# A change to a kernel

A Trainium2 kernel in Tile. Each change is traced through the code before it is run; then its result is given, and at the end why.

## The inputs

From the reference program:

~~~python
D_MODEL = 1024
BATCH = 1
SEQ = 512
DEPTH = 2
D_BRANCH = 512
M_HEADS = 4
M_HEAD_DIM = D_BRANCH // M_HEADS
M_CHUNK = 64
M_CONV = 4
R_BLOCKS = 8
R_BLOCK_DIM = D_BRANCH // R_BLOCKS
R_CONV = 4
R_C = 8.0
A_HEADS = 8
A_HEAD_DIM = D_BRANCH // A_HEADS
IDX_HEADS = 8
IDX_DIM = 64
TOPK_MAX = 256
Q_BLOCK = 128
ROPE_THETA = 10000.0
D_FF = 3 * D_MODEL
FFN_CONV = 3
EPS = 1e-6
IN_SPLITS = (
    2 * D_BRANCH,
    D_BRANCH,
    D_BRANCH,
    M_HEADS,
    M_HEADS,
    D_BRANCH,
    D_BRANCH,
    D_BRANCH,
    D_BRANCH,
    D_BRANCH,
    IDX_HEADS * IDX_DIM,
    IDX_DIM,
    IDX_HEADS,
    3 * D_MODEL,
)
N_IN = sum(IN_SPLITS)
CHUNK = 64
D_RWKV = D_MODEL // 2
HEAD_SIZE = 64
N_HEADS = D_RWKV // HEAD_SIZE
D_DECAY_LORA = max(32, int(round(1.8 * D_MODEL ** 0.5 / 32)) * 32)
D_AAA_LORA = max(32, int(round(1.8 * D_MODEL ** 0.5 / 32)) * 32)
D_MV_LORA = max(32, int(round(0.7 * D_MODEL ** 0.5 / 32)) * 32)
D_POOL = D_MODEL // 2
N_MOD = 6 * D_MODEL
def setup_inputs(seed=0):
    out = dict(first_inputs(seed))
    for name, value in second_inputs(seed + 1).items():
        if name != "x":
            out[name + "_2"] = value
    return out
def setup_inputs(seed=0):
    import zlib
    import numpy as np
    out = dict(_drawn_inputs(seed))
    spreads = {}
    factors = {'mlstm_conv_b': 5.5,
     'mlstm_i_bias': 64.0,
     'mlstm_norm': 5.305,
     'rglru_b_a': 44.713,
     'rglru_b_x': 23.775,
     'ffn_conv_b': 3.239,
     'norm_final': 2.729,
     'v_down_2': 2.987,
     'mu_v_2': 7.021,
     'w_up_2': 8.0,
     'a0_2': 8.0,
     'v0_2': 64.0,
     'v_up_2': 2.956,
     'k_k_2': 15.22,
     'k_a_2': 4.192,
     'lnx_g_2': 10.987,
     'lnx_b_2': 60.595,
     'pool_scale_2': 9.388,
     'norm_ffn': 4.118,
     'norm2_g_2': 3.491}
    for name, (base, spread) in spreads.items():
        noise = np.random.default_rng([zlib.crc32(name.encode()), seed]).standard_normal(out[name].shape)
        drawn = base * np.exp(spread * noise) if base else spread * noise
        out[name] = __import__('jax').numpy.asarray(drawn.astype(out[name].dtype))
    for name, factor in factors.items():
        out[name] = (out[name] * factor).astype(out[name].dtype)
    return out
~~~

## The kernel

This version passes the check below. Parts that the changes do not touch are left out, as marked.

~~~python
from contextlib import ExitStack, contextmanager
import ml_dtypes
import numpy as np
import concourse.bass as bass
import concourse.tile as tile
from concourse import mybir
from concourse._compat import with_exitstack
F32 = mybir.dt.float32
BF16 = mybir.dt.bfloat16
F32R = mybir.dt.float32r
I32 = mybir.dt.int32
ACTF = mybir.ActivationFunctionType
# ... lines 13 to 26 left out
RWC = 64
PW = (2, 4, 8, 16)
EXP_HALF = 0.6065306597126334
# ... lines 30 to 61 left out
UNITS = weight_units()
# ... lines 63 to 129 left out
def pack(inp):
    inp = {k: np.asarray(v) for k, v in inp.items()}
    W = {}
# ... lines 133 to 264 left out
def kernel_body(ctx: ExitStack, tc: tile.TileContext, aps: dict, out: bass.AP, taps=None, stop=None,
                           start=None):
    nc = tc.nc
    V, A, G, T = nc.vector, nc.scalar, nc.gpsimd, nc.tensor
# ... lines 269 to 287 left out
    def U(name, tag, shape=(128, 512), dt=F32):
        return cur[tag][0].tile(list(shape), dt, name=name, tag="u" + tag)
    def SM(name, n, bufs=4):
        return sp.tile([128, n], F32, name=name, tag=name, bufs=bufs)
    def MX(name, tag="lin", banks=1):
        return cur[tag][0].tile([128, banks * 512], F32, name=name, tag="p" + tag)
# ... lines 294 to 324 left out
    def C(n, lo=0, hi=None):
        k, a, b = CST[n]
        return cst[k][:, a + lo:(b if hi is None else a + hi)]
# ... lines 328 to 332 left out
    def split(src, nm, tag, scale=1.0, ltag=None):
# ... lines 334 to 343 left out
    def wunit(key, g, tag=None, sub=None):
        sub = sub or V.tensor_tensor
        i = UIDX[key, g]
        _, _, kt, n = UNITS[i]
# ... lines 348 to 368 left out
    later = []
# ... lines 370 to 385 left out
        for _ in lin_steps(*a, **k):
# ... lines 387 to 464 left out
        yield from lin_steps(key, 4, hs, ev, first=first, fine=fine)
# ... lines 466 to 471 left out
    def rsqrt(v, n, nm):
        y = SM(nm + "y", n)
        t = SM(nm + "t", n)
        V.tensor_scalar(y.bitcast(I32), v.bitcast(I32), -0.5, float(0x5F3759DF), op0=ALU.mult, op1=ALU.add)
        for _ in range(3):
            V.tensor_mul(t, y, y)
            V.scalar_tensor_tensor(t, t, -0.5, v, op0=ALU.mult, op1=ALU.mult)
            V.scalar_tensor_tensor(y, t, 1.5, y, op0=ALU.add, op1=ALU.mult)
        return y
    def square(k, sl=ALL, g=None, last=False):
        for acc, sc in ((sums[0], 1.0),) + (((sums[1], g[:, k:k + 1]),) if g is not None else ()):
# ... lines 483 to 485 left out
            sq = U("sq", "v")
            A.activation(sq[:, sl], x[k][:, sl], ACTF.Square, scale=sc)
            if not last and (k < 4 or acc is sums[0] and k < 7 and sl is HALVES[1]):
                G.tensor_tensor(acc[:, sl], acc[:, sl], sq[:, sl], op=ALU.add)
            else:
                V.tensor_add(acc[:, sl], acc[:, sl], sq[:, sl])
    def bcast(r, dst, sl):
# ... lines 493 to 495 left out
        R = MX("R", first_of("pb", "ch", "nm"))
        T.matmul(R[:, sl], C("ones"), dg, start=True, stop=True)
        A.copy(dst[:, sl], R[:, sl])
    def rms_finish(sl, twice=False):
        ms = MX("ms", first_of("pb", "ch", "nm"))
        with behind() if newest else ExitStack():
            for t in range(4 if twice else 2):
                o = sl.start + t % 2 * 128
                mm = T.matmul(ms[:, t:t + 1], sums[t // 2][:, o:o + 128], C("ones", 0, 1), start=True, stop=True)
        newest[:] = [mm.ins]
        n = 4 if twice else 2
        v = SM("rmsv", 4, 2)[:, :n]
# ... lines 508 to 511 left out
        r = rsqrt(v, n, "rms")
# ... lines 513 to 519 left out
    def normed(g, shift=None):
        hs = [(U("hH", "h", dt=F32R), U("hL", "h", dt=F32R)) for _ in range(KD)]
        def half(sl):
            for k in range(KD):
# ... lines 524 to 526 left out
                if shift is None:
                    A.copy(H, h)
                    if k in (1, 3, 5):
                        G.tensor_tensor(L, h, H.bitcast(F32), op=ALU.subtract)
                    else:
                        given[:] = [V.tensor_sub(L, h, H.bitcast(F32)).ins]
                else:
                    A.activation(H, h, ACTF.Identity, bias=shift[:, k:k + 1], scale=1.0)
                    V.scalar_tensor_tensor(L, h, shift[:, k:k + 1], H.bitcast(F32), op0=ALU.add, op1=ALU.subtract)
# ... lines 536 to 539 left out
    def norm_halves(name, l):
# ... lines 541 to 551 left out
        def one():
            later.extend([[D1, lambda: next(st[0])], [D2, spread]])
        def other():
            run_later()
            later.extend([[d3, lambda: next(st[1])], [d4, spread2]])
        return one, other
    def gain_shift(name, l):
# ... lines 559 to 566 left out
        gn = SM("gn", 8, 1)
        V.tensor_mul(gn, gains[l][:, 0:8], VC("nfin"))
        return gn, mods[l][:, 0:8]
    def taps_conv(ps, taps_w, bias, nt, tag="v"):
        y = U("cv", tag)
        A.activation(y, ps, ACTF.Identity, bias=bias, scale=taps_w[nt - 1])
# ... lines 573 to 575 left out
    def both(*gens):
        gens = [iter(g_) for g_ in gens]
        while gens:
# ... lines 579 to 582 left out
    def together(*gens):
        for _ in both(*gens):
            pass
    def lent(gen, n):
        for _ in range(n):
# ... lines 588 to 590 left out
    def merge(*a, **k):
        for _ in merge_steps(*a, **k):
            pass
    def merge_steps(key_g, key_b, l, hs, ys, merged, tag, ytag, fine=0, done=None, bank="lin"):
        yhl = [split(y, "y", ytag, sc) for y, sc in ys]
        gt = []
        def evg(m, ps):
            t = U("gt", tag)
            A.activation(t, ps, ACTF.Tanh, scale=0.5)
            gt.append(t)
        def evb(m, ps):
# ... lines 602 to 605 left out
            else:
                t = U("mt", tag)
                i = V.scalar_tensor_tensor(t, gt[m], 1.0, ps, op0=ALU.add, op1=ALU.mult)
                G.tensor_tensor(merged[m], merged[m], t, op=ALU.add)
# ... lines 610 to 613 left out
        for _ in range(8):
            for st in sg, sb:
                while not next(st):
# ... lines 617 to 620 left out
    def rope_tables():
# ... lines 622 to 627 left out
        V.tensor_scalar(ang, ang, C("inv"), None, op0=ALU.mult)
# ... lines 629 to 636 left out
        for dst, ph in ((S2, 0.0), (C2, 0.25)):
            k = U("kk", "t")
            V.tensor_scalar(k, ang, float(np.float32(1 / two_pi)), ph, op0=ALU.mult, op1=ALU.add)
            V.tensor_scalar(k, k, MAGIC, None, op0=ALU.add)
            V.tensor_scalar(k, k, MAGIC, None, op0=ALU.subtract)
# ... lines 642 to 649 left out
    def rope_sines():
        for dst, r in angles:
            A.activation(dst, r, ACTF.Sin)
        V.tensor_scalar(CS["s"], CS["s"], C("sgn"), None, op0=ALU.mult)
    def rope(q, n, o, ps=None):
# ... lines 655 to 658 left out
        G.tensor_tensor(sw[:n], sw[:n], CS["s"][:n], op=ALU.mult)
        G.tensor_tensor(o[:n], o[:n], sw[:n], op=ALU.add)
        return r
    def rope_ev(lst, nm, tag):
        def ev(m, ps):
            q = U("rq", "t")
            A.copy(q, ps)
# ... lines 666 to 669 left out
    def dsa_mask(j, qi, kid, wcol, masks):
        wd = 128 * (j + 1)
        acc = U("sc", "sc")
        for h in range(8):
            e, p = h % 2, h // 2
            ps = MX("is", "pb")
            qe = qi[p][e]
            for i, t in enumerate(kid):
                T.matmul(ps[:, :wd], qe[:, j * 128:j * 128 + 128], t[:, :wd], start=(i == 0), stop=(i == 1))
            rl = U("rl", "rl")
            A.activation(rl[:, :wd], ps[:, :wd], ACTF.Relu, scale=64 ** -0.5 * 8 ** -0.5)
# ... lines 681 to 686 left out
        V.tensor_add(acc[:, wd - 128:wd], acc[:, wd - 128:wd], C("dmask"))
        for r in range(TOPK // 8):
            m8 = SM("m8", 8)
# ... lines 690 to 694 left out
    def dsa_attend(j, q, k, v, mk, yc):
        wd = 128 * (j + 1)
        pv = MX("pv", "pv")
        lgs, pts = {}, {}
        def logits(p):
            (qh, ql), (kh, kl) = q[p], k[p]
            at = MX("at", "a2", 2)
            pss = [at[:, e * 512:e * 512 + 512] for e in range(2)]
            for i, (q_, k_) in enumerate(((qh, kh), (ql, kh), (qh, kl))):
                for e, ps in enumerate(pss):
                    r = slice(64 * e, 64 * e + 64)
                    T.matmul(ps[:, :wd], q_[r, j * 128:j * 128 + 128], k_[r, :wd], start=(i == 0), stop=(i == 2))
            return pss
        def softmax(h, ps):
            lg = lgs[h] = U("lg", "t")
            mrow = SM("mrow", 1, 8)
            V.tensor_tensor_reduce(out=lg[:, :wd], in0=ps[:, :wd], in1=mk, scale=64 ** -0.5, scalar=-3e38,
                                   op0=ALU.add, op1=ALU.max, accum_out=mrow)
            nm = SM("nmrow", 1, 8)
            V.tensor_scalar(nm, mrow, -1.0, None, op0=ALU.mult)
            sm = SM("srow", 1, 8)
            A.activation(lg[:, :wd], lg[:, :wd], ACTF.Exp, bias=nm, accum_out=sm)
            rs = SM("rrow", 1, 8)
            V.reciprocal(rs, sm)
            A.activation(lg[:, :wd], lg[:, :wd], ACTF.Copy, scale=rs)
        def transposed(h):
            tp = MX("tp", "pb")
            for i in range(j + 1):
                T.transpose(tp[:, i * 128:i * 128 + 128], lgs[h][:, i * 128:i * 128 + 128], ident)
            pts[h] = U("pt", "t")
            A.copy(pts[h][:, :wd], tp[:, :wd])
        def values(p):
            for i in range(j + 1):
                for h in (2 * p, 2 * p + 1):
                    r = slice(64 * (h % 2), 64 * (h % 2) + 64)
                    T.matmul(pv[r, p * 128:p * 128 + 128], v[i][:, h * 64:h * 64 + 64],
# ... lines 731 to 744 left out
        for p in range(4):
            A.copy(yc[p][:, j * 128:j * 128 + 128], pv[:, p * 128:p * 128 + 128])
    def dsa(q, k, v, masks, yc):
        for j in range(4):
            while j not in masks:
                yield
            yield from dsa_attend(j, q, k, v, masks[j], yc)
    def mgates(smt, l, out):
# ... lines 753 to 756 left out
        G.memset(T1, 0.0)
        V.tensor_copy(pick[r], ident[r, 64:68])
        af = U("af", "rl")
        A.activation(af[r], smt[rf], ACTF.Abs, bias=ifb[rf], scale=1.0)
        A.activation(af[r], af[r], ACTF.Exp, scale=-1.0)
        yield
        A.activation(af[r], af[r], ACTF.Ln, bias=1.0)
        ls = U("ls", "rl")
        V.tensor_scalar(ls[r], smt[rf], ifb[rf], 0.0, op0=ALU.add, op1=ALU.min)
        yield
        V.tensor_scalar(T1[r], smt[r], ifb[r], None, op0=ALU.add)
# ... lines 768 to 771 left out
        V.tensor_tensor_scan(g[r], C("ones")[r, 0:1].to_broadcast([4, S]), ls[r], 0.0, op0=ALU.mult, op1=ALU.add)
# ... lines 773 to 775 left out
        V.tensor_tensor_scan(m[r], ls[r], T1[r], 0.0, op0=ALU.add, op1=ALU.max)
# ... lines 777 to 780 left out
        A.activation(T1[rf], m[r], ACTF.Exp, scale=-1.0)
        yield
        Gt = [U("GtH", "t", dt=F32R), U("GtL", "fd", dt=F32R)]
        A.copy(Gt[0][r], ls[r])
# ... lines 785 to 788 left out
    def mlstm(T1, Gt, q, k, v, mo, ya):
        r = slice(64, 68)
        tp = MX("tc", "pb")
        for t in range(4):
            T.transpose(tp[:, t * 128:t * 128 + 128], T1[:, t * 128:t * 128 + 128], ident)
        col = SM("mcol", 4 * 36, 1).rearrange("p (t c) -> p t c", t=4)
        A.copy(col, tp.rearrange("p (t c) -> p t c", t=4)[:, :, 64:100])
        rest = iter(())
        for h in range(4):
            gb = MX("gb", "pb")
            for i, t in enumerate(Gt):
                T.matmul(gb, pick[r, h:h + 1].to_broadcast([4, 128]), t[r], start=(i == 0), stop=(i == 1))
            gs = U("gs", "t")
            A.copy(gs, gb)
            md = U("md", "t")
            V.tensor_add(md.rearrange("p (t c) -> p t c", t=4), gs.rearrange("p (t c) -> p t c", t=4),
                         C("cmask").unsqueeze(1).to_broadcast([128, 4, 128]))
            P = []
            for i in range(4):
                D = U("D", "t")
                A.activation(D[:, i * 128:i * 128 + 128], md[:, i * 128:i * 128 + 128], ACTF.Exp, bias=col[:, i, h:h + 1])
                if i < 3:
                    A.activation(D[:, i * 128 + 128:], gs[:, i * 128 + 128:], ACTF.Exp, bias=col[:, i, h:h + 1])
                sp_ = MX("sp", "pb")
                T.matmul(sp_[:, i * 128:], k[h][:, i * 128:i * 128 + 128], q[h][:, i * 128:], start=True, stop=True)
# ... lines 814 to 819 left out
            st = SM("bst", 24, 2).rearrange("p (t c) -> p t c", t=4)
            mv = SM("bmv", 8, 2).rearrange("p (t c) -> p t c", t=4)
            for j in range(4):
                o = MX("o", "pb")
                for i in range(j + 1):
                    T.matmul(o[:, :129], P[i][:, j * 128:j * 128 + 128], v[i][:, h, :], start=(i == 0), stop=(i == j))
                A.copy(num[:, j, :], o[:, :129])
# ... lines 827 to 829 left out
            dn = SM("dn", 4, 2)
            V.scalar_tensor_tensor(dn, num[:, :, 128], -1.0, num[:, :, 128], op0=ALU.mult, op1=ALU.max)
            V.tensor_tensor(dn, dn, col[:, :, 32 + h], op=ALU.max)
            rd = SM("rd", 4, 2)
            V.reciprocal(rd, dn)
            vv = SM("vv", 4, 2)
# ... lines 836 to 838 left out
            rs = rsqrt(vv, 4, "mrs")
            V.tensor_mul(rd, rd, rs)
            yield
            def give(h, num, mv, rd):
                for j in range(4):
                    V.tensor_scalar(num[:, j, :128], num[:, j, :128], mv[:, j, 0:1], rd[:, j:j + 1], op0=ALU.subtract,
                                    op1=ALU.mult)
                for _ in range(3):
                    yield
                yt = MX("yt", "pb")
                for j in range(4):
                    T.transpose(yt[:, j * 128:j * 128 + 128], num[:, j, :128], ident)
# ... lines 851 to 853 left out
        for _ in rest:
            yield
        yield
    def rglru(l, xc, gl):
# ... lines 858 to 860 left out
        spl, t0, hb = tmp[:, 0:4], tmp[:, 4:8], tmp[:, 8:16]
        lam = VC("lam", l)
        A.activation(t0, lam, ACTF.Abs)
        A.activation(t0, t0, ACTF.Exp, scale=-1.0)
        A.activation(t0, t0, ACTF.Ln, bias=1.0)
        V.tensor_scalar(spl, lam, -1.0, 0.0, op0=ALU.mult, op1=ALU.max)
        V.tensor_add(spl, spl, t0)
        V.tensor_scalar(spl, spl, 2.0, None, op0=ALU.mult)
        V.tensor_scalar(hb[:, 0:4], VC("rba", l), 0.5, None, op0=ALU.mult)
        V.tensor_scalar(hb[:, 4:8], VC("rbx", l), 0.5, None, op0=ALU.mult)
# ... lines 871 to 878 left out
        for i in range(4):
            tr.append(U("tr", "t"))
            ti = U("ti", "t")
            for nm, t, c in (("wa", tr[i], i), ("wx", ti, 4 + i)):
                ps = MX("rps", "pb")
                T.matmul(ps, wax[nm][:, i * 128:i * 128 + 128], xc[i], start=True, stop=True)
                A.activation(t, ps, ACTF.Tanh, bias=hb[:, c:c + 1], scale=0.5)
            dec.append(U("dec", "fm"))
            A.activation(dec[i], tr[i], ACTF.Exp, bias=ns[:, i:i + 1], scale=ns[:, i:i + 1])
            A.activation(tr[i], tr[i], ACTF.Tanh, bias=spl[:, i:i + 1], scale=spl[:, i:i + 1])
            V.scalar_tensor_tensor(xc[i], ti, 1.0, xc[i], op0=ALU.add, op1=ALU.mult)
            yield
        for i in range(4):
            A.activation(tr[i], tr[i], ACTF.Sqrt, scale=0.25)
# ... lines 893 to 897 left out
    def ffn(l, hs, chunks, names, glu, upd, nxt):
        gs = [{} for _ in chunks]
# ... lines 900 to 938 left out
    def mix1(l):
# ... lines 940 to 943 left out
        tap(f"h{l}", [h for h, _ in hs])
        v = []
        def ev_v(t, ps):
            vt = U("v", "fd")
            A.copy(vt, ps)
# ... lines 949 to 953 left out
        lin_fm(("sm", l), 1, hs, lambda m, ps: A.copy(smt, ps))
        wcol = SM("wcol", 48, 1).rearrange("p (t c) -> p t c", t=4)
        def columns():
            tp = MX("wt")
            for t in range(4):
                T.transpose(tp[:, t * 128:t * 128 + 128], smt[:, t * 128:t * 128 + 128], ident)
            A.copy(wcol, tp.rearrange("p (t c) -> p t c", t=4)[:, :, 64:76])
        soon.append(columns)
        kf = U("kf", "t")
        rope(smt, 64, kf)
        kid = []
        qi, q, k = [], [], []
        masks = {0: C("dmask")}
        roped = []
        def ev_qi(m, ps):
            rq = U("rq", "t")
            A.copy(rq, ps)
            roped.append(U("qo", "t"))
            i = rope(rq, 128, roped[m], ps)
            if m:
                with tc.issue_after(i.ins):
                    if m == 1:
                        A.dma_start(kf[64:128], kf[0:64])
                        kid.extend(split(kf, "k", "fd"))
                    heads(m - 1)
        def heads(m):
            o = roped[m]
            qi.append([])
            for e in range(2):
                t = U("qe", "fm", dt=F32R)
                high, low = slice(64 * e, 64 * e + 64), slice(64 - 64 * e, 128 - 64 * e)
                A.copy(t[high], o[high])
                V.tensor_sub(t[low], o[high], t[high].bitcast(F32))
                qi[m].append(t)
        def chosen(pace):
            n = 0
            for _ in range(4):
                yield
            for j in (1, 2, 3):
                for _ in dsa_mask(j, qi, kid, wcol, masks):
                    yield
                    n += 100 - pace[j - 1]
                    while n >= pace[j - 1]:
# ... lines 997 to 1006 left out
        yc = [U("yc", "fd") for _ in range(4)]
        cw, cb = VC("cw", l), VC("cb", l)
        qk, mv, mo = [], [], []
        def ev_qk(m, ps):
            y = taps_conv(ps, [cw[:, t * 8 + m:t * 8 + m + 1] for t in range(4)], cb[:, m:m + 1], 4)
            s = x[m]
            A.activation(s, y, ACTF.Tanh, scale=0.5)
            V.scalar_tensor_tensor(s, s, 1.0, y, op0=ALU.add, op1=ALU.mult)
            qk.append(s)
        def ev_mv(t, ps):
            vt = U("mv", "fm", (128, 4, 129))
            A.copy(vt[:, :, :128], ps.rearrange("p (h d) -> p h d", h=4))
            G.memset(vt[:, :, 128:129], 1.0)
            mv.append(vt)
        def ev_mo(m, ps):
            t = U("mo", "fm")
            A.activation(t, ps, ACTF.Tanh, scale=0.5)
# ... lines 1024 to 1031 left out
        def gates():
            while 3 not in masks:
# ... lines 1034 to 1036 left out
        for _ in lent(dense, 6):
# ... lines 1038 to 1045 left out
        def ev_rg(m, ps):
            gl.append(U("rg", "fd"))
            A.copy(gl[m], ps)
# ... lines 1049 to 1058 left out
        mnh = SM("mnh", 4, 1)
# ... lines 1060 to 1092 left out
    def final_norm(g):
        def half(sl):
            for k in range(KD):
                A.activation(x[k][:, sl], x[k][:, sl], ACTF.Copy, scale=g[:, k:k + 1])
                E = G if sl is HALVES[0] or k % 3 == 2 else V
# ... lines 1098 to 1105 left out
    def ada_begin():
        csilu[:] = [U("csilu", "cs") for _ in range(2)]
        for i, t in enumerate(csilu):
            nc.sync.dma_start(t, bass.AP(tensor=aps["c"].tensor, offset=aps["c"].offset + i * 512, ap=[[0, 128], [1, 512]]))
            ct = U("ctanh", "ada")
            A.activation(ct, t, ACTF.Tanh, scale=0.5)
            V.scalar_tensor_tensor(t, ct, 1.0, t, op0=ALU.add, op1=ALU.mult)
            G.tensor_scalar(t, t, 0.5, None, op0=ALU.mult)
    def ada_part(after):
# ... lines 1115 to 1117 left out
        sm = SM("adah", 2)
        with tc.issue_after(after):
            for i, t in enumerate(csilu):
                w = U("adaw", "ada")
                nc.sync.dma_start(w, aps["ada"][l, g, :, i * 512:i * 512 + 512])
                V.tensor_tensor_reduce(out=w, in0=w, in1=t, scale=1.0, scalar=0.0, op0=ALU.mult, op1=ALU.add,
# ... lines 1124 to 1126 left out
            if g == 47:
                for i, n in enumerate(("n1", "n2")):
# ... lines 1129 to 1141 left out
    def mix2(l):
# ... lines 1143 to 1147 left out
        om = SM("om", 15, 1)
        hb = SM("h2b", 12, 1)
        with tc.issue_after(settled[0]):
            V.tensor_scalar(om, mu, -1.0, 1.0, op0=ALU.mult, op1=ALU.add)
            for i, n in enumerate(("w0", "a0", "v0")):
                V.tensor_scalar(hb[:, 4 * i:4 * i + 4], VC(n, l), 0.5, None, op0=ALU.mult)
        def shift(y_, ps, c):
            A.activation(y_, ps, ACTF.Identity, bias=0.0, scale=om[:, c:c + 1])
# ... lines 1156 to 1161 left out
        ss, rr, kf = [], [], []
# ... lines 1163 to 1167 left out
        A.activation(ss[0][0:64], ss[0][0:64], ACTF.Tanh)
        for i in (1, 2):
            n = 128 if i == 1 else 96
            A.activation(ss[i][:n], ss[i][:n], ACTF.Tanh, scale=0.5)
            V.tensor_scalar(ss[i][:n], ss[i][:n], 0.5, 0.5, op0=ALU.mult, op1=ALU.add)
        rows = {"wup": ("wa2", 0, 64), "aup": ("wa2", 64, 128), "vup": ("gv", 96, 128)}
        def lora(nm, src, i, tag="T2"):
            ps = MX("lo", tag)
            n, lo, hi = rows[nm]
            T.matmul(ps, wsm[n][lo:hi, i * 128:i * 128 + 128], src[lo:hi], start=True, stop=True)
# ... lines 1178 to 1181 left out
            nc.sync.dma_start(xd[k], x[k])
        rw = Rwkv(l, ss, rr, kf, vf, y, lora, hb)
        def preps(p):
            while len(kf) <= p:
                yield
            yield from rw.prep(p)
            while len(rr) <= p:
                yield
            rw.prep_r(p)
        def kr():
            banks = ("lin", "lin", "T2")
            yield from lin_steps(("2k", l), 4, hs, shift_ev(kf, 4, "kf", "f"), tag=banks, fine=2)
            yield from lin_steps(("2r", l), 4, hs, shift_ev(rr, 0, "rr", "f"), tag=banks, fine=2)
        together(kr(), *[preps(p) for p in range(4)])
        def ev_vf(m, ps):
            t = U("vs", "v")
            A.activation(vf[m], ps, ACTF.Identity, bias=0.0, scale=om[:, 8 + m:9 + m])
# ... lines 1199 to 1205 stand in the diff
            z = U("yb2", "f")
            A.copy(z, ps)
            yb.append(z)
            later.append([20, lambda: pool(g)])
        def pool(g):
            win, z = PW[g], yb[g]
            cs = U("cs", "v")
            V.tensor_tensor_scan(cs, C("ones")[:, 0:1].to_broadcast([128, S]), z, 0.0, op0=ALU.mult, op1=ALU.add)
            d = U("d", "v")
            V.tensor_mul(d[:, :win], cs[:, :win], C("invc", g * 16, g * 16 + win))
            V.tensor_sub(d[:, win:], cs[:, win:], cs[:, :S - win])
            V.tensor_sub(d[:, :win], d[:, :win], z[:, :win])
            V.scalar_tensor_tensor(d[:, win:], d[:, win:], 1.0 / win, z[:, win:], op0=ALU.mult, op1=ALU.subtract)
            def project():
                p2 = MX("p2")
                T.matmul(p2, pwt[:, g * 128:g * 128 + 128], d, start=True, stop=True)
                A.copy(z, p2)
                pooled.append(z)
            later.insert(0, [14, project])
# ... lines 1225 to 1227 left out
        def ev_g1(m, ps):
            gt1.append(U("gt1", "bk%d" % (m // 4)))
            A.activation(gt1[m], ps, ACTF.Tanh, scale=0.5)
        def ev_b1(m, ps):
            merged[m] = U("mg", "f")
            V.scalar_tensor_tensor(merged[m], gt1[m], 1.0, ps, op0=ALU.add, op1=ALU.mult)
        def beside():
            yield from lin_steps(("2v", l), 4, hs, ev_vf, tag=("lin", "T2"), fine=2)
            yield from lin_steps(("2p", l), 4, hs, ev_p, fine=2)
            for n, st in enumerate(lin_steps(("2g1", l), 8, hs, ev_g1, fine=2)):
                yield
                if n % 2 and len(yhl1) < len(pooled) and n >= 22:
                    i = len(yhl1)
                    yhl1.append(split(pooled[i], "y", "f", psc[:, i:i + 1]))
        def tails():
            for _ in range(4):
                yield
            rw.tail()
        yhl1 = []
        fill = beside()
# ... lines 1248 to 1253 stand in the diff
        for Q in range(NQ - 1):
            together(tails(), rw.chain(Q), rw.ready(Q + 1), lent(fill, 9))
        for _ in fill:
            pass
        run_later()
        while len(yhl1) < 4:
            i = len(yhl1)
            yhl1.append(split(pooled[i], "y", "f", psc[:, i:i + 1]))
        wg, sg = split(small("g0", l, "f"), "g", "f"), split(ss[1], "s", "f")
        wt, st = U("wt", "f", dt=F32R), U("st", "f", dt=F32R)
        for t, src, lo in ((wt, wsm["gv"], slice(32, 64)), (st, ss[2], slice(64, 96))):
            A.copy(t[0:96], src[0:96])
            V.tensor_sub(t[lo], src[lo], t[lo].bitcast(F32))
        together(tails(), rw.chain(NQ - 1), lin_steps(("2pr1", l), 8, yhl1, ev_b1, fine=2))
        gt0 = []
        def ev_g0(m, ps):
            gt0.append(U("gt0", "f"))
            A.activation(gt0[m], ps, ACTF.Tanh, scale=0.5)
        def gate():
            for p in range(4):
                yield
                gp = MX("gp", "ch")
                o = slice(p * 128, p * 128 + 128)
                for i, (w_, s_) in enumerate(((wg[0], sg[0]), (wg[0], sg[1]), (wg[1], sg[0]), (wt[0:96], st[0:96]))):
                    T.matmul(gp, w_[:, o], s_, start=(i == 0), stop=(i == 3))
# ... lines 1279 to 1286 left out
        def ev_b0(m, ps):
            t = U("mt", "f")
            i = V.scalar_tensor_tensor(t, gt0[m], 1.0, ps, op0=ALU.add, op1=ALU.mult)
            G.tensor_tensor(merged[m], merged[m], t, op=ALU.add)
# ... lines 1291 to 1294 left out
        def halve(m):
            mhl.append(split(merged[m], "m", "bk%d" % (m // 4), 0.5, "ar"))
        lin_fm(("2pr0", l), 8, yhl, ev_b0, tag="T2")
# ... lines 1298 to 1301 left out
    def ffn2(l):
        md = mods[l]
        hs = ready.pop()
        def glu(c, m, ps):
            y = U("sg", "y")
            A.activation(y, ps, ACTF.Silu)
            def fin(ps_u):
                V.tensor_mul(y, y, ps_u)
                return y, 1.0
            return fin
        ffn(l, hs, [4] * 5 + [2], ("2fg%d", "2fu%d", "2fd%d"), glu, upd(md, 40), ("mix2", l + 1) if l < DEPTH - 1 else ("final", 0))
        tap(f"2xf{l}", x)
    def c4(t):
        return t.rearrange("p (c t) -> p c t", c=4)
    def msk(n, hi=128):
        return C(n)[:hi].unsqueeze(1).to_broadcast([hi, 4, CST[n][2] - CST[n][1]])
    class Rwkv:
        NC = S // RWC
        def __init__(self, l, ss, rr, kf, vf, y, lora, hb):
            self.l, self.ss, self.rr, self.kf, self.vf, self.y, self.lora, self.hb = l, ss, rr, kf, vf, y, lora, hb
            self.AR, self.BK, self.W, self.k2 = [], [], [], []
            self.ka = SM("ka", 8, 2)
# ... lines 1324 to 1356 stand in the diff
                A.copy(rb, rn.unsqueeze(2).to_broadcast([128, 8, 64]))
            yield
            yield
            Rn = MX("Rn", "ch")
            for t in range(4):
                T.transpose(Rn[:, t * 128:t * 128 + 128], rb[:, 2 * t:2 * t + 2].rearrange("p h d -> p (h d)"), ident)
            kk = U("kkn", "f")
# ... lines 1364 to 1379 stand in the diff
                bk = U("bk", "bk%d" % q, (128, 4, 2, 64))
# ... lines 1381 to 1389 stand in the diff
            self.k2.append(k2)
        def prep_r(self, p):
            rr = self.rr[p]
            for q in range(2):
                hs_ = slice(q * 256, q * 256 + 256)
                V.tensor_mul(self.AR[2 * p + q][:, :, 1], c4(self.W[p][:, hs_]), c4(rr[:, hs_]))
            V.scalar_tensor_tensor(rr, rr, VC("rk", self.l)[:, p:p + 1], self.k2[p], op0=ALU.mult, op1=ALU.mult)
        def values(self, p):
            vf, y = self.vf, self.y
            if self.l:
                nc.sync.dma_start(y[p], vfd[p])
                ps = self.lora("vup", self.ss[2], p, tag="ch")
                sv = U("sv", "f")
                A.activation(sv, ps, ACTF.Tanh, bias=self.hb[:, 8 + p:9 + p], scale=0.5)
                G.tensor_tensor(y[p], y[p], vf[p], op=ALU.subtract)
                V.scalar_tensor_tensor(sv, sv, 1.0, y[p], op0=ALU.add, op1=ALU.mult)
                V.scalar_tensor_tensor(vf[p], sv, 0.5, vf[p], op0=ALU.mult, op1=ALU.add)
            else:
                nc.sync.dma_start(vfd[p], vf[p])
        def bonus(self, p):
            bp = MX("bp")
            T.matmul(bp, C("bones"), self.rr[p], start=True, stop=True)
            V.tensor_mul(self.y[p], self.vf[p], bp)
        def begin(self):
            self.states = [t.rearrange("p (i q v) -> p i q v", i=2, q=4)[:, i] for t in sums for i in range(2)]
        def invert(self):
            AR, BK, NC = self.AR, self.BK, self.NC
# ... lines 1417 to 1423 stand in the diff
                        T.matmul(ams[h][:, p], BK[2 * p + c // 4][r, c % 4].rearrange("p s t -> p (s t)"),
                                 AR[2 * p + c // 4][r, c % 4].rearrange("p s t -> p (s t)"), start=True, stop=True)
                for h in range(2):
                    ah = self.AH[c, h] = U("ah", "f", (128, 4, 128))
                    V.tensor_mul(ah, ams[h], msk("mA"))
                    for e in range(2):
                        r = slice(64 * h + 32 * e, 64 * h + 32 * e + 32)
                        A.activation(src[r, :, 4 * c:4 * c + 4],
                                     ah[r, :, 32 * e:32 * e + 32].rearrange("s p t -> s t p"), ACTF.Copy, scale=-1.0)
                if c % 2:
                    yield
            V.transpose(sums2, room)
            Tn = sums2.rearrange("q (t s) -> q t s", t=32)
            V.memset(sums2[:, ::33], 1.0)
            for j in range(1, 31):
                mid = 32 - (31 - j) // 2
                cut = [(lo, hi, U("tm", "f")[:, :(hi - lo) * j].rearrange("q (t s) -> q t s", t=hi - lo))
# ... lines 1441 to 1449 left out
        def ready(self, Q):
            BK = self.BK
            tn = U("tn", "f", (128, 16, 32))
            X = U("X", "f", (128, 16, 32))
            px = MX("px", "T2").rearrange("p (q c) -> p q c", q=16)
            four = [(e, slice(64 * h, 64 * h + 32), slice(64 * h + 32, 64 * h + 64), self.AH[2 * Q + e, h])
                    for e in range(2) for h in range(2)]
            for n, (i, up, lo, ah) in enumerate(four):
                c = 2 * Q + i
                for e, r in enumerate((up, lo)):
                    cp_ = (A.copy, V.tensor_copy, G.tensor_copy)[(2 * n + e) % 3] if Q else V.tensor_copy
# ... lines 1461 to 1465 left out
            for p in range(4):
                for i, up, lo, ah in four:
                    T.matmul(px[lo, 4 * i + p], ah[up, p, 32:64], tn[up, 4 * i + p], start=True, stop=True)
            A.copy(X[32:64, 0:8], px[32:64, 0:8])
            A.copy(X[96:128, 0:8], px[96:128, 0:8])
            yield
            for e in range(2):
                c = 2 * Q + e
                bt = c4(MX("bt", "T2"))
                for p in range(4):
                    T.transpose(bt[:, p], BK[2 * p + c // 4][:, c % 4].rearrange("p s t -> p (s t)"), ident)
                bkt = U("bkt", "f", (128, 4, 128))
                A.copy(bkt, bt)
                for p in range(4):
                    self.BKT[p, c] = bkt[:, p]
                yield
            p2 = MX("p2", "T2").rearrange("p (q c) -> p q c", q=16)
            for p in range(4):
                for i, up, lo, ah in four:
                    T.matmul(p2[up, 4 * i + p], X[lo, 4 * i + p], ah[lo, p, 32:64], start=True, stop=True)
            for i, up, lo, ah in four:
                A.activation(ah[up, :, 32:64], p2[up, 4 * i:4 * i + 4], ACTF.Copy, scale=-1.0)
            yield
        def chain(self, Q):
            AR, AH, BKT, wc, vf, y, NC = self.AR, self.AH, self.BKT, self.wc, self.vf, self.y, self.NC
# ... lines 1491 to 1493 left out
            vt = MX("vt", "ch")
            for p in range(4):
                T.transpose(vt[:, p * 128:p * 128 + 128], vf[p][:, Q * 128:Q * 128 + 128], ident)
            vts = U("vts", "f")
            A.copy(vts, vt)
            yield
            uvs, olds = [], []
            for e in range(2):
                uv = U("uv", "f", (128, 4, 2, 64))
                for h in range(2):
                    A.copy(uv[half[1 - h], :, h],
# ... lines 1505 to 1507 left out
            R = MX("R1", "ch").rearrange("p (e q v) -> p e q v", e=2, q=4)
            for e in range(2):
                for p in range(4):
                    for h in range(2):
                        T.matmul(R[half[h], e, p], AH[2 * Q + e, h][half[1 - h], p, 0:64], uvs[e][half[1 - h], p, h],
                                 start=True, stop=True)
            Rv = U("Rv", "f", (128, 2, 4, 64))
            A.activation(Rv, R, ACTF.Copy, scale=-1.0)
            yield
            for e in range(2):
# ... lines 1518 to 1521 left out
                if st is not None:
                    R = pv4(MX("R", "ch"))
                    for p in range(4):
                        for h in range(2):
                            T.matmul(R[half[h], p], AR[2 * p + q][half[h], cc, 0], st[half[h], p], start=True, stop=True)
                    V.scalar_tensor_tensor(Rs, R, -1.0, Rs, op0=ALU.mult, op1=ALU.add)
                    yield
                up_ = pv4(MX("up", "ch"))
                for p in range(4):
                    for h in range(2):
                        T.matmul(up_[half[h], p], AH[c, h][half[h], p, 0:64], Rs[half[h], p], start=True, stop=True)
                A.copy(uv[half[0], :, 0], up_[half[0]])
                V.tensor_copy(uv[half[1], :, 1], up_[half[1]])
                yield
                if c < NC - 1:
                    sn = pv4(MX("sn", "ch"))
                    for p in range(4):
                        for h in range(2):
                            T.matmul(sn[half[h], p], BKT[p, c][:, half[h]], uv[:, p, h], start=True, stop=True)
                    new = self.states[c % 4]
                    w_ = wc[:, c].unsqueeze(2).to_broadcast([128, 4, 64])
# ... lines 1543 to 1549 left out
            yps = [MX("yp", "ch").rearrange("p (i q v) -> p i q v", i=2, q=4) for _ in range(2)]
            for p in range(4):
                for h, e in ((0, 0), (1, 1), (0, 1), (1, 0)):
                    c = 2 * Q + e
                    if olds[e] is not None:
                        T.matmul(yps[h][half[e], 0, p], AR[2 * p + c // 4][half[h], c % 4, 1], olds[e][half[h], p],
                                 start=True, stop=True)
            for p in range(4):
                for h in range(2):
                    for e in range(2):
                        T.matmul(yps[h][half[e], 1, p], AH[2 * Q + e, h][:, p, 64:128], uvs[e][:, p, h], start=True,
                                 stop=True)
            yn = U("yn", "f", (128, 4, 2, 64))
            for h in range(2):
                r = slice(0, 128)
                if olds[0] is None:
                    A.copy(yn[half[0], :, h], yps[h][half[0], 1])
                    r = half[1]
                A.copy(yn[r, :, h], yps[h][r, 1])
                V.tensor_add(yn[r, :, h], yn[r, :, h], yps[h][r, 0])
            yield
            bs = SM("gst", 48, 2).rearrange("p (q h c) -> p q h c", q=4, h=2)
            mv = SM("gmv", 16, 2).rearrange("p (q h c) -> p q h c", q=4, h=2)
# ... lines 1573 to 1576 left out
            vv = SM("gvv", 8, 2)
            V.tensor_scalar(vv.rearrange("p (q h) -> p q h", q=4), mv[:, :, :, 1], EPS_GN, None, op0=ALU.add)
            rs = rsqrt(vv, 8, "gn")
# ... lines 1580 to 1583 left out
            def tail():
                yt = MX("ytt", "ch")
                for p in range(4):
                    T.transpose(yt[:, p * 128:p * 128 + 128], yn[:, 2 * p:2 * p + 2].rearrange("p h v -> p (h v)"), ident)
# ... lines 1588 to 1591 left out
            if Q < NC // 2 - 1:
                self.tails.append(tail)
            else:
                for _ in range(5):
                    yield
                tail()
        def tail(self):
            while self.tails:
                self.tails.pop(0)()
    try:
        ps_f = dict(lin=4, nm=1, x=3)
        with phase(dict(rope=2), {}):
            for l in range(DEPTH):
                with phase(dict(fd=20, sc=3, rl=2, t=8, fm=16), dict(lin=2, pv=1, pb=3, a2=1)):
                    if l == 0:
                        one, other = norm_halves("mix1", 0)
                        def sumsq(sl):
                            acc = None
                            for t in x2:
                                sq = U("sq", "v")
                                A.activation(sq.rearrange("p (k s) -> p k s", k=2), t[:, :, sl], ACTF.Square)
                                if acc is None:
                                    acc = sq
                                else:
                                    V.tensor_add(acc, acc, sq)
# ... lines 1617 to 1620 left out
                        def second():
# ... lines 1622 to 1626 left out
                            later.append([1, tables])
# ... lines 1628 to 1637 left out
        for l in range(DEPTH):
            with phase(dict(bk0=4, bk1=4, ar=8, room=1, f=33), dict(lin=2, ch=3, T2=3)):
# ... lines 1640 to 1646 left out
def kernel(**inputs):
# ... lines 1648 to 1659 left out
    return np.ascontiguousarray(r.results[0]["out_0_dram"].T)[None]
~~~

## The check

Each version is built for the chip and then run in the instruction-level simulator with its race detector on. The run must end, and the outputs must be finite and agree with the reference within bounds. A version can fail by a data race, a semaphore race, a deadlock, NaN or inf, wrong values, a read of memory that it has not written, or a refusal by the build. The simulator fills memory that was never written with NaN and refuses most reads of bytes that still belong to an earlier tile. Tile gives a tile its slot at its first write; tiles of one tag take their slots in the order in which the code first writes them, while other ready work may be reordered; a deadlock over slots is found when the kernel is built.

## Change 1, to the kernel above

~~~diff
--- before.py
+++ after.py
@@ -1199,7 +1199,6 @@
             A.activation(t, ps, ACTF.Identity, bias=0.0, scale=mu[:, 8 + m:9 + m])
             G.tensor_tensor(vf[m][:, 1:], vf[m][:, 1:], t[:, :S - 1], op=ALU.add)
             rw.values(m)
-            later.append([14, lambda: rw.bonus(m)])
         pwt = small("pw", l, "f")
         yb, pooled = [], []
         def ev_p(g, ps):
@@ -1248,6 +1247,8 @@
         for _ in lent(fill, 4):
             pass
         together(rw.invert(), lent(fill, 27))
+        for m in range(4):
+            later.insert(m, [8, lambda m=m: rw.bonus(m)])
         rw.begin()
         NQ = S // (2 * RWC)
         together(rw.ready(0), lent(fill, 5))
@@ -1324,33 +1325,40 @@
             with tc.issue_after(settled[0]):
                 V.tensor_scalar(self.ka[:, 0:4], VC("ka", l), 0.5, None, op0=ALU.mult)
                 V.tensor_scalar(self.ka[:, 4:8], VC("ka", l), -0.5, 1.0, op0=ALU.mult, op1=ALU.add)
+            self.eb = SM("eb", 1, 2)
+            G.memset(self.eb, -0.5 * EXP_HALF)
             self.wc = SM("wc", self.NC * 4, 2).rearrange("p (c q) -> p c q", c=self.NC)
-            self.AH, self.BKT, self.tails, self.sq = {}, {}, [], []
+            self.AH, self.BKT, self.tails, self.sq, self.rn = {}, {}, [], [], []
             self.st = None
         def prep(self, p):
             l, ss, kf, lora, hb, NC = self.l, self.ss, self.kf, self.lora, self.hb, self.NC
             ps, ps2 = lora("wup", ss[0], p), lora("aup", ss[0], p)
             lw = U("lw", "f")
             A.activation(lw, ps, ACTF.Tanh, bias=hb[:, p:p + 1], scale=0.5)
-            G.tensor_scalar(lw, lw, -0.5 * EXP_HALF, -0.5 * EXP_HALF, op0=ALU.mult, op1=ALU.add)
+            a = U("a", "f")
+            A.activation(a, ps2, ACTF.Tanh, bias=hb[:, 4 + p:5 + p], scale=0.5)
+            A.activation(lw, lw, ACTF.Identity, bias=self.eb, scale=-0.5 * EXP_HALF)
             Lc = U("Lc", "f")
             V.tensor_tensor_scan(Lc, C("cs"), lw, 0.0, op0=ALU.mult, op1=ALU.add)
-            a = U("a", "f")
-            A.activation(a, ps2, ACTF.Tanh, bias=hb[:, 4 + p:5 + p], scale=0.5)
             yield
             kcol = VC("kk", l)[:, p:p + 1]
             sq = U("ksq", "f")
             self.sq.append(A.activation(sq, kf[p], ACTF.Square, scale=kcol).ins)
             yield
-            n2 = MX("n2", "ch")
+            if p % 2 == 0:
+                self.n2 = MX("n2", "ch")
+            n2 = self.n2
             for t in range(4):
-                T.matmul(n2[:, 2 * t:2 * t + 2], sq[:, t * 128:t * 128 + 128], C("hsel"), start=True, stop=True)
-            nv = SM("knv", 8)
-            V.tensor_scalar(nv, n2[:, 0:8], 1e-24, None, op0=ALU.max)
-            rn = rsqrt(nv, 8, "kn")
+                T.matmul(n2[:, 8 * (p % 2) + 2 * t:8 * (p % 2) + 2 * t + 2], sq[:, t * 128:t * 128 + 128], C("hsel"),
+                         start=True, stop=True)
+            if p % 2:
+                nv = SM("knv", 16)
+                V.tensor_scalar(nv, n2[:, 0:16], 1e-24, None, op0=ALU.max)
+                self.rn.append(rsqrt(nv, 16, "kn"))
+            while len(self.rn) <= p // 2:
+                yield
+            rn = self.rn[p // 2][:, 8 * (p % 2):8 * (p % 2) + 8]
             for _ in range(3):
-                yield
-            while len(self.sq) < min(p + 2, 4):
                 yield
             rb = U("rnb", "f", (128, 8, 64))
             with tc.issue_after(self.sq[-1]):
@@ -1364,16 +1372,13 @@
             V.scalar_tensor_tensor(kk, kf[p], kcol, Rn, op0=ALU.mult, op1=ALU.mult)
             k2 = U("k2", "f")
             A.activation(k2, a, ACTF.Identity, bias=self.ka[:, 4 + p:5 + p], scale=self.ka[:, p:p + 1])
-            G.tensor_tensor(k2, k2, kf[p], op=ALU.mult)
-            yield
+            V.tensor_mul(k2, k2, kf[p])
             W = U("W", "f")
             A.activation(W, Lc, ACTF.Exp)
-            Wi = U("Wi", "f")
-            A.activation(Wi, Lc, ACTF.Exp, scale=-1.0)
-            G.tensor_tensor(Lc, Lc, lw, op=ALU.subtract)
-            A.activation(Lc, Lc, ACTF.Exp)
+            A.activation(Lc, Lc, ACTF.Exp, scale=-1.0)
+            Wi = Lc
             V.scalar_tensor_tensor(a, a, 1.0, kk, op0=ALU.add, op1=ALU.mult)
-            G.tensor_copy(self.wc[:, :, p], W.rearrange("p (c t) -> p c t", c=NC)[:, :, RWC - 1])
+            A.copy(self.wc[:, :, p], W.rearrange("p (c t) -> p c t", c=NC)[:, :, RWC - 1])
             yield
             for q in range(2):
                 hs_ = slice(q * 256, q * 256 + 256)
@@ -1381,9 +1386,10 @@
                 for h in range(2):
                     r = slice(64 * h, 64 * h + 64)
                     V.scalar_tensor_tensor(bk[r, :, h], c4(a[r, hs_]), 0.5, c4(Wi[r, hs_]), op0=ALU.mult, op1=ALU.mult)
-                    G.tensor_tensor(bk[r, :, 1 - h], c4(k2[r, hs_]), c4(Wi[r, hs_]), op=ALU.mult)
+                    V.tensor_mul(bk[r, :, 1 - h], c4(k2[r, hs_]), c4(Wi[r, hs_]))
                 ar = U("ar", "ar", (128, 4, 2, 64))
-                V.tensor_mul(ar[:, :, 0], c4(Lc[:, hs_]), c4(kk[:, hs_]))
+                V.tensor_mul(ar[:, :, 0, 1:], c4(W[:, hs_])[:, :, :RWC - 1], c4(kk[:, hs_])[:, :, 1:])
+                A.copy(ar[:, :, 0, 0], c4(kk[:, hs_])[:, :, 0])
                 self.BK.append(bk)
                 self.AR.append(ar)
             self.W.append(W)
@@ -1417,7 +1423,7 @@
             room = U("room", "room", (128, 2 * S))
             src = self.inv = room.rearrange("q (t x) -> q t x", t=32)
             for c in range(NC):
-                ams = [c4(MX("am", "T2")) for _ in range(2)]
+                ams = [c4(MX("am", ("T2", "ch")[c % 2])) for _ in range(2)]
                 for p in range(4):
                     for h in range(2):
                         r = slice(64 * h, 64 * h + 64)
~~~

### Trace

1. The hunks, in order.
   - `ev_vf`: `later.append([14, lambda: rw.bonus(m)])` is removed.
   - After `invert`: four `[8, lambda m=m: rw.bonus(m)]` entries are inserted at the head of `later` (PSUM tag `lin`; reads `rr`, `vf`; writes `y`).
   - `__init__`: new column `eb` and new list `self.rn`.
   - `prep`: `lw` is scaled on the scalar engine. One `n2` bank (tag `ch`) serves two values of `p`, with columns 0:8 and 8:16. `knv`/`kn*` widen to 16. The `len(self.sq)` wait becomes a wait on `len(self.rn)`.
   - `prep`, second half: `Wi` aliases `Lc`, the exclusive decay comes from shifted `W`, several operations change engine and one yield goes.
   - `invert`: `am` alternates between tags `T2` and `ch`.

2. Does the deferred bonus bind the right `m`? `lambda m=m` fixes 0, 1, 2, 3. `insert(m, ...)` puts them at positions 0..3, or at the end of a shorter list, in order. `bonus` overwrites `self.y[p]` from `vf[p]` and `bp`, and `values(p)` has already finished with `y[p]` in code order. The first consumer would be a tail after `chain(0)`. The countdown code and the body of `tail` are left out, so the margin cannot be counted. `rr` lives longer in tag `f`, whose total of 33 cannot be formed from the printed lines. These two stay open at low weight.

3. Is `eb` legal and written before its read? `G.memset(self.eb, -0.5 * EXP_HALF)` stands in `__init__`, before any `prep`. It is a [128, 1] fp32 SBUF tile. The Trainium skill's ScalarE page gives ACTIVATE as func(scale·in + bias) with a per-partition bias, so `lw` = c·tanh + c, the same value the removed line gave.

4. Can the shared `n2` bank lose data? For p=0 the four matmuls write columns 0:2, 2:4, 4:6, 6:8; for p=1 they write 8:10 up to 14:16. All have `start=True, stop=True` and disjoint columns. The skill's PSUM page says the first matmul clears bits over the bank, not data, and no group here accumulates over several matmuls. `n2[:, 0:16]` is read only in the odd trip, after all eight matmuls. Could p=2 replace `self.n2` before p=1 takes it? `kf[2]` arrives no earlier than `kf[1]`, and both go through two yields, so p=1 takes it in an earlier round. In one and the same round the generator list order puts p=1 first, provided the omitted body of `both` walks the list forward. That closes.

5. Is the shifted decay equal to the old one? The old value was exp(Lc − lw), which is `W` at t−1 inside a chunk and 1 at the chunk start, given that `cs` resets the scan there. The new code writes `ar[:, :, 0, 1:]` ([128, 4, 63]) from `W[..., :63]` times `kk[..., 1:]`, and `ar[:, :, 0, 0]` from `kk` at t=0. All 64 positions are covered. `A.activation(Lc, Lc, ACTF.Exp, scale=-1.0)` follows the read of `Lc` into `W`, and no later line wants the raw `Lc`. The algebra holds. The operations moved from the Pool to V or A touch ordinary fp32 SBUF views.

6. Does the `rn` wait always end, and what does it do to the pace of the generators? `together(kr(), *[preps(p) for p in range(4)])` advances the generators in rounds.
   - Let prep(1) reach its `n2` matmuls in round r. By then prep(0) has done its own matmuls and stands in `while len(self.rn) <= p // 2: yield` with `len(self.rn)` = 0.
   - If prep(0) is stepped before prep(1), it tests in round r, finds 0 <= 0 and yields again.
   - prep(1) then executes `self.rn.append(...)`, tests 1 <= 0 as false and falls straight into `for _ in range(3): yield`, stopping at the first of the three.
   - In round r+1 prep(0) sees the list filled and stops at its first of three; prep(1) is at its second.
   So the wait ends, but prep(1) leads prep(0) by one round.

7. Does anything put prep(0) back in front? From there both run the same unconditional code: three yields, `rb`, two yields, `Rn` and `kk`, then the printed remainder with its `yield` before `for q in range(2)`. No printed wait depends on `p` after the `rn` one; the old `while len(self.sq) < min(p + 2, 4)` is gone. prep(1) therefore arrives at the appends one round ahead. If the omitted body of `both` stepped its generators backward, prep(1) would still come first within the same round.

8. Does the order of arrival matter? The results are stored by `self.BK.append(bk)`, `self.AR.append(ar)`, `self.W.append(W)` and `self.k2.append(k2)`. These are positional, and `__init__` leaves the lists empty. With prep(1) first:
   - `AR[0], AR[1]` and `BK[0], BK[1]` hold p=1, while `AR[2], AR[3]` and `BK[2], BK[3]` hold p=0.
   - `W[0]` and `k2[0]` hold p=1; `W[1]` and `k2[1]` hold p=0.
   For the second pair, prep(3) appends `rn[1]` and leads prep(2) in the same way, so entries 4..7 are swapped too.

9. Do the readers undo the swap? `prep_r(p)` computes `self.AR[2 * p + q][:, :, 1]` from `self.W[p]` and `rr = self.rr[p]`. For p=0 it joins the r of heads 0 and 1 with the decay and tile of heads 2 and 3. The bonus product `rr * rk[:, p] * self.k2[p]` pairs r of one head pair with k of another. `chain` uses `vf[p]` and `wc[:, c]`; `wc` is written by true `p` (`self.wc[:, :, p]`), so decay and values belong to other heads than `BK[2 * p + c // 4]`. Nothing translates the index. Every buffer is still written and finite, so the damage is to values only.

10. Does the swap make `prep_r` index missing entries? `rr` is produced only after the four `kf` units in `kr`, and `preps(p)` waits for `len(rr) > p`. prep_r(0) also follows prep(0), when at least two entries pairs exist for each list. No index error arises.

11. Does `issue_after(self.sq[-1])` form a cycle? It names a Square already traced, so the edge points backward in code order; that closes.

12. Are the `am` banks safe? Even c takes two of the three `T2` banks, odd c two of the three `ch` banks; each is read by `V.tensor_mul(ah, ams[h], ...)` directly. No hold across a yield appears in the printed lines.

13. Weighing: the one certain fault is the inverted append order inside each pair (1 before 0, 3 before 2), independent of the schedule, giving finite but mismatched heads in the recurrence. The open counts on `later` and on tag `f` are only possible faults. The forecast is that the version builds and runs to its end with outputs that disagree with the reference.

Verdict before the run: it gives wrong values (chance of passing: 6 in 100).

### Result

The version produced NaN or inf.

~~~text
NonfiniteError: gst_20482 has 82 nonfinite elements, 10.677083333333332%
~~~

## Trying a fix

Steps 6 to 9 found it. `gst_20482` is the `gst` tile in `chain`; 82 of 768 elements, 10.677%, fits 128 partitions by six statistics. Only step 9's "finite" needs correcting: another head's `wc` cannot cancel `Wi`, up to about exp(38.8), so states likely grow over the chunks until the statistics in `gst` overflow.

~~~diff
--- before.py
+++ after.py
@@ -1321,5 +1321,5 @@
         def __init__(self, l, ss, rr, kf, vf, y, lora, hb):
             self.l, self.ss, self.rr, self.kf, self.vf, self.y, self.lora, self.hb = l, ss, rr, kf, vf, y, lora, hb
-            self.AR, self.BK, self.W, self.k2 = [], [], [], []
+            self.AR, self.BK, self.W, self.k2 = [None] * 8, [None] * 8, [None] * 4, [None] * 4
             self.ka = SM("ka", 8, 2)
             with tc.issue_after(settled[0]):
@@ -1391,8 +1391,8 @@
                 V.tensor_mul(ar[:, :, 0, 1:], c4(W[:, hs_])[:, :, :RWC - 1], c4(kk[:, hs_])[:, :, 1:])
                 A.copy(ar[:, :, 0, 0], c4(kk[:, hs_])[:, :, 0])
-                self.BK.append(bk)
-                self.AR.append(ar)
-            self.W.append(W)
-            self.k2.append(k2)
+                self.BK[2 * p + q] = bk
+                self.AR[2 * p + q] = ar
+            self.W[p] = W
+            self.k2[p] = k2
         def prep_r(self, p):
             rr = self.rr[p]
~~~

Each tile is now stored under its own `p` and `q`, so whichever generator arrives first, `prep_r`, `invert`, `ready` and `chain` read matching heads. `prep_r(p)` follows its own `prep(p)`, so no entry is still None. No tile is added and the order of first writes stays, so the slot counts should hold. A left-out reader that tests a list's length, or a late `bonus` hidden by the NaN, remains a small risk. Chance of passing: 87 in 100.

The patched version passed the check.

The run confirms that storing by `p` and `q` is enough; the patched version was not run on a chip. It cures the fault, adds no wait and gives up no part of the change. A wait before the appends would also do. "Only step 9's "finite"" is false: step 13 repeats it. "cannot cancel" is too strong: it need not. The printed view of `gst` has six columns for each `q` and `h`, which fits the count; the lines that fill it, and part of the state update through which an overflow would run, are left out. Overflow as the route is therefore an inference, and no run tested it or any hunk alone.

## Why change 1 failed

The deciding rule comes from the code: where readers index by `p`, list position must equal `p`. Before the change, `while len(self.sq) < min(p + 2, 4)` released the lower prep when the next had only traced its Square, with four yields still ahead of it, so the appends came in order. A chip would execute the same wrongly paired operands, so it is harmed too, although its exact values were not run.

The trace in hindsight. Steps 6 to 8 found the cause. Step 9 went wrong in its last sentence, "Every buffer is still written and finite, so the damage is to values only", and step 13 ranked "finite but mismatched heads" on it. Finiteness was assumed without bounding any product.

The printed code invited that bound. `RWC = 64` and `EXP_HALF` give the exponent per chunk, and `self.states` carries the result through the chunks. Step 9 had already noted that `wc` belongs to other heads, but did not carry it into this arithmetic.

The two points left open in steps 2 and 13, the deferred bonus and the `f` slots, are both present in the patched version, which passes; neither caused this failure.

To carry over. When a change adds, removes or moves a wait or a yield in interleaved generators, check whether results that are appended to lists and read by index still arrive in index order. If they do not, bound the mismatched exp(-L) and decay products over all chunks before forecasting finite values.
